# A change to a kernel

A Trainium2 kernel in raw Bass. Each change is traced through the code before it is run; then its result is given, and at the end why.

## The inputs

From the reference program:

~~~python
D_MODEL = 1024
BATCH = 1
SEQ = 256
DEPTH = 1
DEC_BATCH = 8
DEC_SEQ = 8
PAST_LEN = 2048
PAGE_SIZE = 128
SSD_D_INNER = D_MODEL
SSD_HEADDIM = 64
SSD_HEADS = SSD_D_INNER // SSD_HEADDIM
SSD_GROUPS = 2
SSD_STATE = 128
SSD_CONV = 4
SSD_CHUNK = 128
SSD_CONV_DIM = SSD_D_INNER + 2 * SSD_GROUPS * SSD_STATE
S5_WIDTH = D_MODEL
S5_GROUP = 16
S5_GROUPS = S5_WIDTH // S5_GROUP
S5_STATE = 64
IN_PROJ_SPLITS = (
    SSD_D_INNER,
    SSD_D_INNER + SSD_CONV_DIM,
    SSD_D_INNER + SSD_CONV_DIM + SSD_HEADS,
    SSD_D_INNER + SSD_CONV_DIM + SSD_HEADS + S5_WIDTH,
    SSD_D_INNER + SSD_CONV_DIM + SSD_HEADS + S5_WIDTH + D_MODEL,
)
IN_PROJ_DIM = SSD_D_INNER + SSD_CONV_DIM + SSD_HEADS + S5_WIDTH + 2 * D_MODEL
MEM_LEN = 256
MEM_HEADS = 4
MEM_HEAD_DIM = D_MODEL // MEM_HEADS
MOE_GROUPS = 4
MOE_EXPERTS_PER_GROUP = 8
MOE_TOP_K = 2
MOE_D_FF = D_MODEL // 2
NORM_EPS = 1e-6
kernel_name = 'hybrid_ssd_s5_memxattn_hmoe_step'
~~~

The reference program's inputs, by name, type and shape:

~~~text
x_prompt: float32 [1, 256, 1024]
x_sample: float32 [8, 8, 1024]
state_conv: float32 [1, 8, 3, 1536]
state_ssd: float32 [1, 8, 16, 64, 128]
state_s5_re: float32 [1, 8, 64, 64]
state_s5_im: float32 [1, 8, 64, 64]
cache_mem_k: float32 [1, 8, 256, 4, 256]
cache_mem_v: float32 [1, 8, 256, 4, 256]
mem_prompt: float32 [1, 256, 1024]
norm_mix_g: float32 [1, 1024]
w_in: float32 [1, 1024, 5648]
conv_w: float32 [1, 4, 1536]
conv_b: float32 [1, 1536]
ssd_dt_bias: float32 [1, 16]
ssd_a_log: float32 [1, 16]
ssd_d: float32 [1, 16]
ssd_norm_g: float32 [1, 1024]
w_ssd_branch: float32 [1, 1024, 1024]
s5_lambda_re: float32 [1, 64, 64]
s5_lambda_im: float32 [1, 64, 64]
s5_log_step: float32 [1, 64]
s5_b_re: float32 [1, 64, 64, 16]
s5_b_im: float32 [1, 64, 64, 16]
s5_c_re: float32 [1, 64, 16, 64]
s5_c_im: float32 [1, 64, 16, 64]
s5_d: float32 [1, 1024]
w_glu: float32 [1, 1024, 2048]
b_glu: float32 [1, 2048]
w_mix_out: float32 [1, 1024, 1024]
norm_mem_q_g: float32 [1, 1024]
norm_mem_kv_g: float32 [1, 1024]
w_mem_q: float32 [1, 1024, 1024]
w_mem_k: float32 [1, 1024, 1024]
w_mem_v: float32 [1, 1024, 1024]
w_mem_o: float32 [1, 1024, 1024]
norm_ffn_g: float32 [1, 1024]
w_router_group: float32 [1, 1024, 4]
b_router_group: float32 [1, 4]
w_router_expert: float32 [1, 1024, 32]
b_router_expert: float32 [1, 32]
w_exp_gate: float32 [1, 4, 8, 1024, 512]
w_exp_up: float32 [1, 4, 8, 1024, 512]
w_exp_down: float32 [1, 4, 8, 512, 1024]
norm_final_g: float32 [1024]
~~~

## The kernel

This version passes the check below. Parts that the changes do not touch are left out, as marked.

~~~python
from contextlib import ExitStack
import concourse.bass as bass
from concourse import mybir
F32 = mybir.dt.float32
F32R = mybir.dt.float32r
I32 = mybir.dt.int32
ACT = mybir.ActivationFunctionType
ALU = mybir.AluOpType
AX = mybir.AxisListType
P = 128
D = 1024
KT = D // P
NP, NS = 256, 64
T = NP + NS
# ... lines 15 to 17 left out
CD = 1536
CT = CD // P
HEADS, HD = 16, 64
# ... lines 21 to 24 left out
NG, NE, TOPF = 4, 8, 512
EPS = 1e-6
# ... lines 27 to 80 left out
Q = LS
NCK = T // Q
PCK = NP // Q
HST = NST // 2
COL = {"z": 0, "xbc": D, "dt": D + CD, "u5": D + CD + HEADS, "ga": D + CD + HEADS + D, "gb": D + CD + HEADS + 2 * D}
V_MIX, V_SSD, V_Q, V_KV, V_FFN, V_D5, V_GLU, V_CW, V_CB = 0, 8, 16, 24, 32, 40, 48, 64, 112
BLOCKS = (
    [(f"u5{i}", "w_in", COL["u5"] + BLK * i) for i in range(2)]
    + [(f"mk{i}", "w_mem_k", BLK * i) for i in range(2)]
    + [(f"mv{i}", "w_mem_v", BLK * i) for i in range(2)]
    + [(f"xbc{i}", "w_in", COL["xbc"] + BLK * i) for i in range(3)]
    + [(f"z{i}", "w_in", COL["z"] + BLK * i) for i in range(2)]
    + [(f"ga{i}", "w_in", COL["ga"] + BLK * i) for i in range(2)]
    + [("gb0", "w_in", COL["gb"])]
    + [(f"sb{i}", "w_ssd_branch", BLK * i) for i in range(2)]
    + [("gb1", "w_in", COL["gb"] + BLK)]
    + [("gv0", "w_glu", 0), ("gg0", "w_glu", D), ("gv1", "w_glu", BLK), ("gg1", "w_glu", D + BLK)]
# ... lines 98 to 114 left out
LATE = {5: ["dtT"], 7: ["dt3"], 9: ["cs"]}
def plan():
# ... lines 117 to 120 left out
    j += [f"u5{m}" for m in range(6, KT)]
    j += ["s5h", "cvs"]
    j += [f"ct{q}" for q in range(4)]
# ... lines 124 to 134 stand in the diff
    j.append("z2")
    j += [f"ecs{q}" for q in range(4)]
    for c in range(NC):
        j += [f"tr{c}0", f"tr{c}1", f"tb{c}", f"cb{c}"]
    j += [f"cs{hd}" for hd in range(4)]
    j += ["s00", "s01", "h00a", "h00b"]
    for t in range(KT):
        if t + 2 < KT:
            j += [f"cs{2 * t + 4}", f"cs{2 * t + 5}"]
        j.append(f"yi{t}")
        if t < KT - 1:
# ... lines 146 to 153 stand in the diff
    for u in range(4):
        j += [f"mx{u}{c}" for c in range(NC - (u == 3))]
        if u:
# ... lines 157 to 159 left out
    for k in range(NB):
        if k < NB - 1:
            j.append(f"sc{k + 1}")
        j.append(f"pt{k}")
        if k:
            j.append(f"ot{k - 1}")
        j.append(f"sp{k}")
        if k < NB - 1:
            j += [f"kt{k + 1}{i}" for i in range(4)]
        j.append(f"ao{k}")
    j.append(f"ot{NB - 1}")
# ... lines 171 to 182 left out
SEMS = (
    "ld_vec ld_par ld_x ld_mem ld_small ld_s5 ld_b ld_st0 ld_st1 ld_st2 ld_st3 ld_k0 ld_k1 ld_k2 ld_v0 ld_v1 ld_v2 ld_h ld_fin "
    "dve act pool consts rows ss var rs0 xn s5w s5c s5par bmat btab rtab rot hprev sls ctab kbd xc convout "
    "u5_out u5_in "
    "zs dtx sp_e dt_ready cs_in wdec etot bblk zf ze csm mt y_done ysq yr yn glu_used "
    "whi wlo hn_hi hn_lo yb_hi yb_lo u5_hi u5_lo mrg_hi mrg_lo q_hi q_lo ao_hi ao_lo diag rsb ssq rsn tn wrg nmax prn nmax_s pexp_s sb_full ob_full osb zeroed lgT rt_lg nm rt_a rt_e rt_m rt_d rt_x window npass "
    "raw_rest unit_done half_done hg rsf fys sil hid sel selw side4 side5 side6 side7 got4 got5 got6 got7 y_a y_b pass_done fy "
        "out_kv out_s5 out_st0 out_st1 out_st2 out_st3 out_hl ss_fin out_y out_y0"
).split()
def layer(nc, a, o):
    ctx = ExitStack()
    with ctx:
        def sb(name, shape, dt=F32):
            return ctx.enter_context(nc.sbuf_tensor(name, shape, dt))
        def sem(name):
            return ctx.enter_context(nc.semaphore(name))
        ring_at = (nc.sbuf_base + 31) // 32 * 32
        ring = sb("ring", [P, RING * 4096])
        work_at = (nc.sbuf_base + 31) // 32 * 32
        work = sb("work", [P, 23820])
# ... lines 203 to 225 left out
        ident = sb("ident", [P, P])
        ones = sb("ones", [P, P])
        upto = sb("upto", [P, P])
        before = sb("before", [P, P])
        upto_s = sb("upto_s", [NS, NB, LS])
        same_s = sb("same_s", [NS, NB, LS])
# ... lines 232 to 238 stand in the diff
            for d in dims:
                n *= d
            at = early_at[0]
            early_at[0] += n
            return view(early[:, at:at + n], dims)
        lpow = of_early(2, Q + 1, NST)
        slp = of_early(2, NST)
        vec = sb("vec", [P, 124])
        lam = of_early(104)
# ... lines 248 to 254 stand in the diff
        alog = of_early(HEADS)
        cst = of_early(CT, 3 * NB)
        last3 = of_early(CT, 27)
        ss = sb("ss", [P, 5])
        ssp = sb("ssp", [P, NC, 4])
        g2 = sb("g2", [P, KT])
        var = sb("var", [P, 5])
        rs0 = sb("rs0", [P, 5])
        tab = sb("tab", [P, 1])
        rs1 = sb("rs1", [P, 5])
        rs = sb("rs", [P, 5])
        comb = sb("comb", [P, NC, NE])
        np_i = sb("np_i", [P, 1], I32)
        win = sb("win", [P, 10])
        ranks = sb("ranks", [P, ES])
        psum = [ctx.enter_context(nc.psum_tensor(f"bank{i}", [P, 512], F32)) for i in range(8)]
# ... lines 271 to 275 left out
        def bank(job):
            return psum[BANK[job][0]]
        def got(eng, job):
            b, turn = BANK[job]
            eng.wait_ge(full[b], turn + 1)
        def done(eng, job):
            b, turn = BANK[job]
            eng.wait_ge(free[b], turn + 1)
        def emptied(ins, job):
            ins.then_inc(free[BANK[job][0]], 1)
# ... lines 286 to 293 left out
        xt = r(0, NC, D)
        hnT = w(0, KT, T)
        u5T = w(2560, Q, KT, NCK)
# ... lines 297 to 317 left out
        yT = [view(ring[:, 21504 + 1024 * i:22528 + 1024 * i], (Q, 4, 2, S5K)) for i in range(2)]
        sls = view(ring[:, 24064:24576], (2, NB * NST))
        kbd = [view(ring[:, 17408:21504], (4, Q, P)), w(13056, 4, Q, P)]
# ... lines 321 to 359 left out
        dtS = w(19584, T)
        zT = view(ring[:, 8192:8192 + KT * T], (KT, T))
        ysq = w(9216, KT, T)
        yv, yr0, yr1, rb = (w(21376 + 320 * i, T) for i in range(4))
# ... lines 364 to 391 left out
        tT = [w(18296 + T * k, T) for k in range(KT - 1)] + [w(8704, T)]
# ... lines 393 to 395 left out
        lgT = w(6144, T)
# ... lines 397 to 414 left out
        fy = [w(1024 * i, D) for i in range(NC)]
# ... lines 416 to 428 left out
        def _(sp):
# ... lines 430 to 446 left out
            def small(dst, src, sem_):
                sp.dma_start(dst, src).then_inc(s[sem_], 16)
# ... lines 449 to 459 left out
            for ri, name in enumerate(("s5_b_re", "s5_b_im")):
                small(bnat[:, ri], a[name][0].rearrange("(s h) n k -> (h n) s k", h=2), "ld_b")
            load_block(1)
            for ri, name in enumerate(("state_s5_re", "state_s5_im")):
                small(st_nat[:, ri], a[name][0].rearrange("(r b) (s h) n -> (b s) r (h n)", r=2, h=2), "ld_s5")
            small(cv_nat[0:3 * NB], a["state_conv"][0].rearrange("b t n -> (b t) n"), "ld_s5")
            for ri, name in enumerate(("s5_c_re", "s5_c_im")):
# ... lines 467 to 473 stand in the diff
            small(alog[:, :], a["ssd_a_log"].to_broadcast([P, HEADS]), "ld_small")
            small(rbias[:, 0:NG], a["b_router_group"].to_broadcast([P, NG]), "ld_small")
            small(rbias[:, NG:], a["b_router_expert"].to_broadcast([P, NG * NE]), "ld_small")
            small(g2[:, :], a["norm_ffn_g"][0].rearrange("(p k) -> p k", p=P), "ld_small")
            done(sp, "u57")
            sp.dma_start(scr, u5T.rearrange("p j t c -> p (j t c)")).then_inc(s["u5_out"], 16)
            load_block(BIDX["mk1"])
            sp.wait_ge(s["u5_out"], 16)
            for j in range(Q):
                sp.dma_start(ug[S5K * j:S5K * (j + 1)], scr.rearrange("(g k) (j f) -> j k g f", k=S5K, j=Q)[j]).then_inc(
# ... lines 484 to 490 stand in the diff
                    sp.wait_ge(s["out_s5"], 128)
                if t == 4:
# ... lines 493 to 512 left out
            sp.dma_start(gfin[1], g_final[:, BLK:D].to_broadcast([P, BLK])).then_inc(s["ld_fin"], 16)
# ... lines 514 to 534 left out
            def left(m):
# ... lines 536 to 552 left out
                elif at == "wT":
                    sp.wait_ge(s["lgT"], 1)
# ... lines 555 to 568 left out
            sp.wait_ge(s["fy"], 2)
            sp.dma_start(o["yp"][0, 0:P], fy[0]).then_inc(s["out_y0"], 16)
            sp.wait_ge(s["fy"], 3)
            sp.dma_start(o["yp"][0, P:NP, 0:BLK], fy[1][:, 0:BLK]).then_inc(s["out_y0"], 16)
        @block.gpsimd
        def _(pool):
            n = [0]
            def q(ins):
                n[0] += 1
                ins.then_inc(s["pool"], 1)
                pool.wait_ge(s["pool"], n[0])
# ... lines 580 to 582 left out
            for v, c in ((ident, 0.0), (ones, 1.0), (upto, 1.0), (before, 1.0), (half2, 0.0)):
# ... lines 584 to 589 left out
            keep(ident[:, :], [[-1, P]], 0, 1, 1.0, ALU.not_equal)
            keep(upto[:, :], [[1, P]], 0, -1, 0.0)
            keep(before[:, :], [[1, P]], -1, -1, 0.0)
            keep(upto_s[:, :, :], [[LS, NB], [1, LS]], 0, -1, 0.0)
            keep(upto_s[:, :, :], [[-LS, NB], [0, LS]], 0, 1, 0.0)
            keep(same_s[:, :, :], [[-LS, NB], [0, LS]], 0, 1, 0.0)
# ... lines 596 to 601 stand in the diff
            pool.wait_ge(s["ss"], 4)
            pool.memset(rot[:, 0, :, 0:1], 1.0)
            q(pool.memset(rot[:, 1, :, 0:1], 0.0))
# ... lines 605 to 617 left out
            pool.wait_ge(s["ld_small"], 16 * 8)
            pool.tensor_tensor(wr[:, :, :], wr[:, :, :], vec[:, V_FFN:V_FFN + KT].unsqueeze(2).to_broadcast([P, KT, NG + NG * NE]),
# ... lines 620 to 623 left out
            for ri in range(2):
# ... lines 625 to 628 left out
                ins = pool.tensor_tensor(out, out, sin[:, ri, :, PCK:NCK].rearrange("p s b -> p b s"), ALU.add)
# ... lines 630 to 658 left out
        def _(act):
            n = [0]
            def q(ins):
                n[0] += 1
                ins.then_inc(s["act"], 1)
                act.wait_ge(s["act"], n[0])
# ... lines 665 to 677 left out
            act.wait_ge(s["consts"], 1)
# ... lines 679 to 716 left out
            def states_back(i):
# ... lines 718 to 722 left out
                for ri in range(2):
                    ins = act.activation(hprev[:, ri, sts, PCK:NCK], h0s[:, ri, :, sts].rearrange("p b s -> p s b"), ACT.Copy)
                ins.then_inc(s["hprev"], 1)
            for job in STAGE:
# ... lines 727 to 737 left out
                else:
                    if m == 0:
                        act.wait_ge(s["rtab"], 1)
                    emptied(act.activation(sin[:, :, 4 * m:4 * m + 4], bank(job)[:, 0:8 * NCK].rearrange(
# ... lines 742 to 758 left out
            for m in range(CT):
                conv_in(m)
                if m == 2:
                    states_back(1)
                    act.wait_ge(s["sls"], 1)
                if m >= 2:
# ... lines 765 to 771 stand in the diff
                    act.wait_ge(s["dtx"], 1)
                    q(act.activation(dtl, dte, ACT.Exp))
                    act.activation(dtl, dtl, ACT.Ln, bias=1.0).then_inc(s["sp_e"], 1)
            conv_silu(CT - 2)
# ... lines 776 to 782 stand in the diff
                    emptied(act.activation(yT[ft % 2][0:NCK, :, :, h_], bank(job)[0:NCK, :].rearrange(
                        "p (s q k) -> p q s k", s=4, q=Q), ACT.Copy), job)
            chunk_states(0)
            chunk_states(1)
            for ft in range(KT):
                job = f"fy{ft}"
                got(act, job)
                emptied(act.activation(u5T[:, :, ft], bank(job)[:, 0:T].rearrange("p (j c) -> p j c", j=Q), ACT.Copy), job)
# ... lines 791 to 836 left out
            def rest_z(m):
                act.wait_ge(s["zf"], m - 2)
                act.activation(zT[:, m], psum[6 + (m - 3) % 2][:, 0:T], ACT.Copy).then_inc(s["ze"], 1)
# ... lines 840 to 856 left out
            def split_unit(u):
                if u < UNITS:
                    n = SPLIT0 + u // 2
                    act.wait_ge(w_in_sem[n % STAT_SLOTS], loads(n))
                    if u >= 2:
                        got(act, UNIT_LAST[u - 2])
                    act.activation(uhi[u % 2], unit_raw(u), ACT.Copy).then_inc(s["whi"], 1)
            got(act, "yi7")
            split_unit(0)
# ... lines 866 to 868 left out
            for k in range(KT):
                act.activation(hn_hi[:, k], hnT[:, k], ACT.Copy).then_inc(s["hn_hi"], 1)
            split_unit(1)
# ... lines 872 to 879 left out
            for m in range(KT):
                act.wait_ge(s["y_done"], m + 1)
                act.activation(ysq[:, m], y[:, m], ACT.Square).then_inc(s["ysq"], 1)
            act.wait_ge(s["out_st2"], 32)
            act.wait_ge(s["out_st3"], 32)
            for m in range(KT):
# ... lines 886 to 891 stand in the diff
                    for k in range(KT):
                        act.wait_ge(s["yn"], k + 1)
                        act.activation(yb_hi[:, k], y[:, k], ACT.Copy).then_inc(s["yb_hi"], 1)
                got(act, f"ga{m}")
                emptied(act.activation(mrg[:, m], bank(f"ga{m}")[:, 0:T], ACT.Tanh, scale=0.5), f"ga{m}")
            def gate_b(m):
                got(act, f"gb{m}")
                emptied(act.activation(thB[m], bank(f"gb{m}")[:, 0:T], ACT.Tanh, scale=0.5), f"gb{m}")
            for m in range(4):
                if m % 2 == 0:
                    split_unit(unit_of("gb0") + m // 2 + 1)
                gate_b(m)
            for i in range(4):
                split_unit(unit_of("sb0") + i + 1)
            for m in range(4, KT):
                if m % 2 == 0:
# ... lines 908 to 914 stand in the diff
                act.activation(mrg_hi[:, m], mrg[:, m], ACT.Copy).then_inc(s["mrg_hi"], 1)
            for m in range(KT):
                if m % 4 == 0:
                    if m:
                        act.wait_ge(s["glu_used"], m)
                    for k in range(m, m + 4):
                        if k % 2 == 0:
                            split_unit(unit_of(f"gv{m // 4}") + (k - m) // 2 + 1)
# ... lines 923 to 925 left out
                if m % 2 == 0:
                    split_unit(unit_of(f"gg{m // 4}") + m % 4 // 2 + 1)
# ... lines 928 to 944 left out
            for i in range(3):
                split_unit(unit_of("mx0") + i + 1)
# ... lines 947 to 951 left out
            split_unit(unit_of("q0"))
# ... lines 953 to 979 left out
            def sample_exps(b):
                act.wait_ge(s["nmax_s"], b + 1)
                act.activation(spr[b % 2], psum[6][:, 0:MEM], ACT.Exp, bias=satt[:, b % 2, 0:1],
# ... lines 983 to 1008 left out
            def features(k):
                got(act, f"ft{k}")
                emptied(act.activation(tT[k], bank(f"ft{k}")[:, 0:T], ACT.Copy), f"ft{k}")
            for i in range(3):
                if i < 2:
                    split_unit(unit_of("o0") + i + 2)
# ... lines 1015 to 1021 left out
            features(5)
            unit_squares("o", 4 * NC, 3, 2)
# ... lines 1024 to 1030 stand in the diff
                act.activation(tn[0:R, c], h[0:R, c].rearrange("p (q k) -> p k q", k=KT), ACT.Copy, scale=rs[0:R, c:c + 1]).then_inc(
                    s["tn"], 1)
            act.wait_ge(s["rt_a"], 1)
            act.activation(rt[:, 2, :, 0:NG], rt[:, 1, :, 0:NG], ACT.Exp).then_inc(s["rt_e"], 1)
# ... lines 1035 to 1037 left out
            with act.Fori(0, npass) as rr:
                def side(item):
                    b, n_ = USE[item]
                    act.wait_ge(s[f"side{b}"], rr * USES[b] + (n_ + 1))
                    return psum[b]
# ... lines 1043 to 1053 left out
                def gated(i):
# ... lines 1055 to 1057 left out
                    act.activation(gs, psum[0][:, :], ACT.Silu).then_inc(s["sil"], 1)
# ... lines 1059 to 1066 left out
                def outputs(i):
# ... lines 1068 to 1070 left out
                    act.activation(ysb[:, 0:BLK], psum[2][:, :], ACT.Copy).then_inc(s["y_a"], 1)
# ... lines 1072 to 1100 left out
            act.dma_start(o["ys"].rearrange("b l d -> (b l) d"), fy[NC - 1][0:NS]).then_inc(s["out_y"], 16)
            act.wait_ge(s["fy"], 4)
            act.dma_start(o["yp"][0, P:NP, BLK:D], fy[1][:, BLK:D]).then_inc(s["out_y"], 16)
        @block.tensor
        def _(pe):
            at = [0]
            def take(job):
                assert PLAN[at[0]] == job, (PLAN[at[0]], job)
                at[0] += 1
                b, turn = BANK[job]
                if turn:
                    pe.wait_ge(free[b], turn)
                return psum[b]
            def end(ins, job):
                ins.then_inc(full[BANK[job][0]], 1)
            def tr(out, in_, rows=P):
                return nc.tensor.transpose(out, in_, ident[0:rows, 0:rows])
# ... lines 1118 to 1137 left out
            pe.wait_ge(s["consts"], 1)
# ... lines 1139 to 1202 left out
            def chunk_in(i):
# ... lines 1204 to 1209 left out
                for st in range(4 * i, 4 * i + 4):
                    for ri in range(2):
                        for h_ in range(2):
                            c0 = NCK * (4 * ri + st % 4)
                            ins = nc.tensor.matmul(b[64 * h_:64 * h_ + 64, c0:c0 + NCK], bT[:, st % HST, ri, 64 * h_:64 * h_ + 64],
                                                   ug[:, 2 * (st % 4) + h_, NCK * (st // 4):NCK * (st // 4 + 1)],
                                                   start=True, stop=True)
                end(ins, f"hi{i}")
            for job in STAGE:
# ... lines 1219 to 1225 left out
                elif kind == "bt":
                    b = take(job)
                    pe.wait_ge(s["btab"], m // 8 + 1)
                    for k in range(2):
                        for ri in range(2):
                            st = 2 * m + k
                            ins = tr(b[:, P * (2 * k + ri):P * (2 * k + ri + 1)],
# ... lines 1233 to 1237 left out
            al = [ones[:, :], ones[:, :], same_s[:, :, :].rearrange("p b l -> p (b l)")]
            for m in range(CT):
                proj("xbc", m, hnT, T)
                if m == 5:
# ... lines 1242 to 1255 stand in the diff
                    pe.wait_ge(s["dt_ready"], 1)
                    for c in range(NC):
                        R = ROWS[c]
                        nc.tensor.matmul(b[0:R, HEADS * c:HEADS * (c + 1)], up[c], dtA[0:R, c], start=True, stop=True)
                        ins = nc.tensor.matmul(b[0:R, 48 + HEADS * c:48 + HEADS * (c + 1)], al[c], dtA[0:R, c],
                                               start=True, stop=True)
                    end(ins, "cs")
            def chunk_out(ft):
# ... lines 1264 to 1266 left out
                for st in range(4 * ft, 4 * ft + 4):
                    for ri in range(2):
                        for h_ in range(2):
                            half = slice(64 * h_, 64 * h_ + 64)
                            ins = nc.tensor.matmul(bs[h_][0:NCK, P * (st % 4):P * (st % 4 + 1)], hprev[half, ri, st],
# ... lines 1272 to 1275 left out
            def taps(i):
                b = take(f"kk{i}")
                for st in range(HST * i, HST * (i + 1)):
                    k, f = st % 4, st // 4 % 4
                    for ri in range(2):
                        ins = nc.tensor.matmul(b[32 * k:32 * k + 32, P * f:P * (f + 1)],
                                               bx[:, ri, st].rearrange("p h k -> p (h k)"),
                                               ctab[i][:, st % HST, ri, 1:Q + 1].rearrange("p q k -> p (q k)"),
                                               start=(ri == 0), stop=(ri == 1))
                end(ins, f"kk{i}")
            def chunk_sum(ft):
# ... lines 1287 to 1309 stand in the diff
                    for j in range(4):
                        ins = tr(b[:, P * j:P * (j + 1)], kT[:, 4 * hf + j, P * m:P * (m + 1)])
                    end(ins, f"ko{m}{hf}")
            proj("z", 0, hnT, T)
            b = take("s5o0")
            for ri in range(2):
                ins = tr(b[0:NST, P * ri:P * (ri + 1)], slp[:, ri])
# ... lines 1317 to 1319 left out
            for ri in range(2):
                for k in range(2):
                    ins = tr(b[:, P * (2 * ri + k):P * (2 * ri + k + 1)], sls[:, ri, P * k:P * (k + 1)])
            end(ins, "s5o1")
            proj("z", 1, hnT, T)
            pe.wait_ge(s["convout"], CT)
            for i in range(3):
                b = take(f"nc{i}")
                for j in range(4):
                    ins = tr(b[0:27, P * j:P * (j + 1)], last3[:, 4 * i + j])
# ... lines 1330 to 1332 left out
            for c in range(NC):
                R, c0 = ROWS[c], HEADS * (NC + c - 1)
                for i in range(4):
                    ins = nc.tensor.matmul(b[32 * i:32 * i + 32, P * c:P * c + R], dtf[0:R, c0:c0 + 2 * HEADS], up[c],
                                           start=True, stop=True)
            end(ins, "cumT")
            proj("z", 2, hnT, T)
            done(pe, "cumT")
            bs = [take(f"ecs{i}") for i in range(4)]
            for k in range(2):
                for i in range(4):
                    rows, hd = slice(32 * i, 32 * i + 32), 32 * i + 16 + 2 * (2 * i + k)
                    for q_ in range(2):
                        ins = nc.tensor.matmul(bs[i][64 * q_:64 * q_ + 64, 192 * k:192 * (k + 1)],
                                               ident[rows, hd + q_:hd + q_ + 1].to_broadcast([32, HD]), cumT[rows, P:T],
# ... lines 1348 to 1379 left out
            def decays(t):
                bs = [take(f"cs{hd}") for hd in (2 * t, 2 * t + 1)]
                for b, hd in zip(bs, (2 * t, 2 * t + 1)):
                    r0 = 32 * (hd % 4)
# ... lines 1384 to 1438 left out
            for i in range(2):
                b = take(f"hl{i}")
                for j in range(4):
                    ins = tr(b[:, P * j:P * (j + 1)], hl[:, P * (4 * i + j):P * (4 * i + j + 1)])
# ... lines 1443 to 1464 left out
            def tok_split(kind, i, c, hi_, lo_):
                job = f"{kind}{i}{c}"
# ... lines 1467 to 1477 stand in the diff
            pe.wait_ge(s["yb_lo"], KT)
            for m in range(KT):
                proj_split("sb", m, yb_hi, yb_lo)
            for m in range(4, KT):
                proj_split("gb", m, hn_hi, hn_lo)
# ... lines 1483 to 1487 left out
            def rows_in(k):
                b = take(f"fq{k}")
                for c in range(NC):
                    done(pe, f"mx{k // 2}{c}")
                    ins = tr(b[:, P * c:P * c + ROWS[c]], h[0:ROWS[c], c, P * k:P * (k + 1)], ROWS[c])
# ... lines 1493 to 1575 left out
            for k in range(NB):
# ... lines 1577 to 1581 left out
                for i in range(2):
                    ins = tr(b[:, P * i:P * (i + 1)], pr[k % 2][:, P * i:P * (i + 1)])
# ... lines 1584 to 1588 left out
                for i in range(2):
                    ins = tr(b[:, P * i:P * (i + 1)], spr[k % 2][:, P * i:P * (i + 1)])
# ... lines 1591 to 1605 left out
                for h_ in range(MH):
                    for i in range(2):
                        ins = nc.tensor.matmul(psum[7][32 * h_:32 * h_ + LS, 0:MD], spT[k % 2][:, i, 32 * h_:32 * h_ + LS],
# ... lines 1609 to 1613 left out
            def features(k):
                b = take(f"ft{k}")
                for c in range(NC):
                    done(pe, f"o{k // 2}{c}")
                    ins = tr(b[:, P * c:P * c + ROWS[c]], h[0:ROWS[c], c, P * k:P * (k + 1)], ROWS[c])
                end(ins, f"ft{k}")
            def logits(k):
# ... lines 1621 to 1627 stand in the diff
            for i in range(4):
                for c in range(NC):
                    if i == 0:
# ... lines 1631 to 1647 left out
            logits(6)
            logits(7)
            b = take("lg")
# ... lines 1651 to 1657 stand in the diff
                for _ in range(n):
                    nc.tensor.matmul(psum[7][:, :], ones[:, :], h[:, 0, 0:BLK], start=True, stop=True)
            busy(6)
            pe.wait_ge(s["rt_m"], 1)
            nx = NG * NE
            nc.tensor.matmul(b[:, 0:NC * nx], before[:, :], moh[:, :, NG:], start=True, stop=False)
            for c in range(NC - 1):
                ins = nc.tensor.matmul(b[:, nx * (c + 1):NC * nx], ones[:, :],
                                       moh[:, c:c + 1, NG:].to_broadcast([P, NC - 1 - c, nx]), start=False, stop=(c == NC - 2))
            end(ins, "rk")
            for c in range(NC):
                R = ROWS[c]
                ins = nc.tensor.matmul(psum[7][:, 0:nx], ones[0:R, :], moh[0:R, c, NG:], start=(c == 0), stop=(c == NC - 1))
# ... lines 1671 to 1676 left out
            with pe.Fori(0, npass) as rr:
                def side(item):
# ... lines 1679 to 1681 left out
                    return psum[b]
# ... lines 1683 to 1793 left out
        def _(dve):
            n = [0]
            def q(ins):
                n[0] += 1
                ins.then_inc(s["dve"], 1)
                dve.wait_ge(s["dve"], n[0])
            TT, TS, STT = dve.tensor_tensor, dve.tensor_scalar, dve.scalar_tensor_tensor
            def root(use, cols=slice(0, NC)):
                TS(var[:, cols], ss[:, cols], 1.0 / D, EPS, ALU.mult, ALU.add).then_inc(s["var"], 1)
# ... lines 1803 to 1815 left out
            dve.wait_ge(s["consts"], 1)
# ... lines 1817 to 1824 left out
            TS(var[:, 0:NC], ss[:, 0:NC], 1.0 / D, EPS, ALU.mult, ALU.add).then_inc(s["var"], 1)
# ... lines 1826 to 1829 left out
            TS(hglu[:, :], vec[:, V_GLU + KT:V_GLU + 2 * KT], 0.5, None, ALU.mult).then_inc(s["s5w"], 1)
# ... lines 1831 to 1850 left out
            TS(redc, redc, PI, -PI, ALU.min, ALU.max).then_inc(s["s5w"], 1)
# ... lines 1852 to 1862 left out
            def scaled(c):
                TS(xn[c], memraw[:, c], rs[:, NC + c:NC + c + 1], None, ALU.mult).then_inc(s["xn"], 1)
# ... lines 1865 to 1955 left out
            for ri in range(2):
                for h_ in range(2):
                    TS(bx[:, ri, :, h_], bb[:, ri], half2[:, h_:h_ + 1], None, ALU.mult).then_inc(s["bmat"], 1)
# ... lines 1959 to 2001 left out
            for m in range(CT):
                conv(m)
                if m == 7:
                    got(dve, "dt3")
                    dve.wait_ge(s["ld_small"], 16 * 8)
                    TT(dtx[:, 0:2], bank("dt3")[:, 0:32].rearrange("p (c n) -> p c n", c=2),
                       dtb[:, :].unsqueeze(1).to_broadcast([P, 2, HEADS]), ALU.add)
                    emptied(TT(dtx[0:NS, 2], bank("dt3")[0:NS, 32:48], dtb[0:NS, :], ALU.add), "dt3")
                    done(dve, "dt3")
                    q(TS(dtm, dtx, -1.0, None, ALU.mult))
                    TT(dte, dtx, dtm, ALU.min).then_inc(s["dtx"], 1)
                if m == 8:
                    dve.wait_ge(s["dtx"], 1)
                    q(TS(dtm, dtx, 0.0, None, ALU.max))
                    dve.wait_ge(s["sp_e"], 2)
                    q(TT(dt_, dtm, dtl, ALU.add))
                    STT(out=dtA, in0=dt_, scalar=-1.0, in1=anegb.unsqueeze(1).to_broadcast([P, NC, HEADS]),
# ... lines 2019 to 2027 left out
            def block_taps(ft):
                job = f"kk{ft // 4}"
                if ft % 4 == 0:
                    got(dve, job)
                out = kbd[ft // 4][:, ft % 4].rearrange("p q (g k) -> p q g k", g=8)
                tap = bank(job)[:, P * (ft % 4):P * (ft % 4 + 1)].rearrange("p (q k) -> p q k", q=Q)
                mask = sel16[:, :, :].rearrange("p a b -> p (a b)")
                ins = TT(out, tap.unsqueeze(2).to_broadcast([P, Q, 8, S5K]),
                         mask.unsqueeze(1).unsqueeze(3).to_broadcast([P, Q, 8, S5K]), ALU.mult)
                if ft % 4 == 3:
                    emptied(ins, job)
                    done(dve, job)
                else:
                    q(ins)
# ... lines 2042 to 2049 stand in the diff
                R = ROWS[c]
                for i in range(2):
                    job = f"tr{c}{i}"
# ... lines 2053 to 2109 left out
            def split_unit(u):
                if u < UNITS:
                    dve.wait_ge(s["whi"], u + 1)
                    TT(ulo[u % 2], unit_raw(u), uhi[u % 2].bitcast(F32), ALU.subtract).then_inc(s["wlo"], 1)
# ... lines 2114 to 2116 left out
            split_unit(0)
            dve.wait_ge(s["zf"], 5)
            for k in range(KT):
                low("hn", (hn_hi, hn_lo), hnT, lambda x: x[:, k], k + 1)
            split_unit(1)
            dve.wait_ge(s["zs"], 1)
            for m in range(KT):
                TT(y[:, m], y[:, m], zT[:, m], ALU.mult).then_inc(s["y_done"], 1)
# ... lines 2125 to 2131 stand in the diff
            q(TT(yr1, yr1, yv, ALU.mult))
            q(TS(yr1, yr1, -0.5, 1.5, ALU.mult, ALU.add))
            q(TT(rb, yr0, yr1, ALU.mult))
# ... lines 2135 to 2141 stand in the diff
            split_unit(6)
            for m in range(KT):
                if m % 2 == 0:
                    split_unit(unit_of("sb0") + m // 2 + 1)
                got(dve, f"sb{m}")
                done(dve, f"ga{m}")
                emptied(STT(out=mrg[:, m], in0=mrg[:, m], scalar=1.0, in1=bank(f"sb{m}")[:, 0:T], op0=ALU.add, op1=ALU.mult),
                        f"sb{m}")
            done(dve, "sb7")
            split_unit(unit_of("gb1", 1))
            low("u5", (u5_hi, u5_lo), u5T, lambda x: x, 1)
            split_unit(unit_of("gv0", 0))
            for m in range(KT):
                if m % 4 == 0:
                    for i in range(2):
                        split_unit(unit_of(f"gv{m // 4}") + i + 1)
                if m % 2 == 0:
                    split_unit(unit_of(f"gg{m // 4}") + m % 4 // 2 + 1)
# ... lines 2160 to 2193 left out
            TS(var[:, 0:NC], ss[:, 0:NC], 1.0 / D, EPS, ALU.mult, ALU.add).then_inc(s["var"], 1)
# ... lines 2195 to 2203 left out
            dve.memset(psum[7][:, :], 0.0).then_inc(s["zeroed"], 1)
# ... lines 2205 to 2220 left out
            def minus_max(v, src, name):
                q(dve.reduce_max(v[:, 3:4], src[:, 0:MEM], AX.X))
                TS(v[:, 0:1], v[:, 3:4], -1.0, None, ALU.mult).then_inc(s[name], 1)
            def normalized(k):
# ... lines 2225 to 2227 left out
                TS(pr[k % 2], pr[k % 2], v[:, 2:3], None, ALU.mult).then_inc(s["prn"], 1)
# ... lines 2229 to 2245 left out
            for k in range(NB):
# ... lines 2247 to 2259 left out
                TS(oS, psum[7][:, 0:MD], v[:, 2:3], None, ALU.mult).then_inc(s["osb"], 1)
# ... lines 2261 to 2285 left out
            TS(var[:, 0:NC], ss[:, 0:NC], 1.0 / D, EPS, ALU.mult, ALU.add).then_inc(s["var"], 1)
# ... lines 2287 to 2313 left out
            TT(rt[:, 1, :, 0:NG], lgG, wide(top(0), NG), ALU.subtract).then_inc(s["rt_a"], 1)
# ... lines 2315 to 2345 left out
            TS(np_i[:, :], rt[:, 21, 0, 0:1], 1.0, None, ALU.add).then_inc(s["npass"], 1)
            npass = passes(dve)
            with dve.Fori(0, npass) as rr:
# ... lines 2349 to 2367 left out
                def next_window():
                    TS(ranks[:, :], ranks[:, :], float(ES), None, ALU.add).then_inc(s["window"], 1)
# ... lines 2370 to 2384 left out
                def outputs(i):
# ... lines 2386 to 2388 left out
                    dve.tensor_copy(ysb[:, BLK:D], psum[3][:, :]).then_inc(s["y_b"], 1)
# ... lines 2390 to 2438 left out
                STT(out=var[:, 0:NC], in0=ssp[:, :, 1], scalar=1.0 / D, in1=var[:, 0:NC], op0=ALU.mult, op1=ALU.add).then_inc(s["var"], 1)
                dve.wait_ge(s["rs0"], rr + 5)
            newton(slice(0, NC), "rsf")
            for c in range(NC - 1):
                R = ROWS[c]
                for i in range(2):
                    v = slice(BLK * i, BLK * (i + 1))
                    STT(out=fy[c][0:R, v], in0=h[0:R, c, v], scalar=rs[0:R, c:c + 1], in1=gfin[i][0:R], op0=ALU.mult,
                              op1=ALU.mult).then_inc(s["fy"], 1)
# ... lines 2448 to 2476 left out
~~~

## The check

Each version is built for the chip and then run in the instruction-level simulator with its race detector on. The run must end, and the outputs must be finite and agree with the reference within bounds. A version can fail by a data race, a semaphore race, a deadlock, NaN or inf, wrong values, a read of memory that it has not written, or a refusal by the build. The simulator fills memory that was never written with NaN and refuses most reads of bytes that still belong to an earlier tile.

## Change 1, to the kernel above

~~~diff
--- before.py
+++ after.py
@@ -124,11 +124,13 @@
     j += STAGE
     for m in range(CT):
         j += [f"xbc{m}"] + LATE.get(m, [])
-    j += ["ye0", "yo0", "ye1", "yo1", "kk0", "kk1"]
+    j += ["ye0", "yo0", "ye1", "yo1", "kk0"]
     for ft in range(KT):
-        j.append(f"fy{ft}")
+        j += [f"fy{ft}", f"ty{ft}"]
         if ft + 2 < KT:
             j += [f"ye{ft + 2}", f"yo{ft + 2}"]
+        if ft == 0:
+            j.append("kk1")
     j += ["ko00", "ko01", "ko10", "ko11"]
     j += ["z0", "s5o0", "s5o1", "z1"] + [f"nc{q}" for q in range(3)]
     j += ["cumT"]
@@ -146,8 +148,8 @@
             j += [f"h0{t + 1}a", f"h0{t + 1}b"]
         j += [f"yx{t}", f"ns{t}a", f"ns{t}b"]
     j += ["s10", "s11", "hl0", "hl1"]
-    j += [f"ga{m}" for m in range(4)] + ["ssy"]
-    j += [f"ga{m}" for m in range(4, KT)] + [f"gb{m}" for m in range(4)]
+    j += [f"ga{m}" for m in range(4)] + ["ss4", "ga4", "ssy"]
+    j += [f"ga{m}" for m in range(5, KT)] + [f"gb{m}" for m in range(4)]
     j += [f"sb{m}" for m in range(KT)] + [f"gb{m}" for m in range(4, KT)]
     for h in range(2):
         j += [f"gv{m}" for m in range(4 * h, 4 * h + 4)] + [f"gg{m}" for m in range(4 * h, 4 * h + 4)]
@@ -232,7 +234,9 @@
         iota = sb("iota", [P, P + 1])
         half2 = sb("half2", [P, 2])
         sel16 = sb("sel16", [P, 4, 2])
-        early = sb("early", [P, 2092])
+        fold4 = sb("fold4", [P, HEADS])
+        fold2 = sb("fold2", [P, NG + NG * NE])
+        early = sb("early", [P, 2220])
         early_at = [0]
         def of_early(*dims):
             n = 1
@@ -248,7 +252,7 @@
         hglu = sb("hglu", [P, KT])
         e = sb("e", [P, 8, 2, NST])
         s5p = sb("s5p", [P, 16, NST])
-        wdt = of_early(KT, HEADS)
+        wdt = of_early(KT, 2 * HEADS)
         wr = sb("wr", [P, KT, NG + NG * NE])
         rbias = sb("rbias", [P, NG + NG * NE])
         dtb = of_early(HEADS)
@@ -467,7 +471,8 @@
                 for h_ in range(2):
                     small(cnat[:, ri, :, h_], a[name][0].rearrange("(t i) k n -> (i k) t n", i=8), "ld_s5")
             load_block(BIDX["mk0"])
-            small(wdt[:, :, :], a["w_in"][0][:, COL["dt"]:COL["dt"] + HEADS].rearrange("(k p) n -> p k n", p=P), "ld_small")
+            sp.wait_ge(s["consts"], 1)
+            small(wdt[:, :, 0:HEADS], a["w_in"][0][:, COL["dt"]:COL["dt"] + HEADS].rearrange("(k p) n -> p k n", p=P), "ld_small")
             small(wr[:, :, 0:NG], a["w_router_group"][0].rearrange("(k p) n -> p k n", p=P), "ld_small")
             small(wr[:, :, NG:], a["w_router_expert"][0].rearrange("(k p) n -> p k n", p=P), "ld_small")
             small(dtb[:, :], a["ssd_dt_bias"].to_broadcast([P, HEADS]), "ld_small")
@@ -484,7 +489,7 @@
                     s["u5_in"], 16)
             for n in range(BIDX["mv0"], BIDX["z1"] + 1):
                 load_block(n)
-            got(sp, "fy7")
+            got(sp, "ty7")
             done(sp, "s5o1")
             for t in range(KT):
                 if t == 2:
@@ -596,6 +601,11 @@
             keep(same_s[:, :, :], [[LS, NB], [0, LS]], LS - 1, -1, 0.0)
             keep(sel16[:, :, :], [[-32, 4], [-16, 2]], 0, 1, 0.0)
             keep(sel16[:, :, :], [[32, 4], [16, 2]], 15, -1, 0.0)
+            q(pool.tensor_copy(fold4[:, :], ident[:, 0:HEADS]))
+            for i in range(1, 4):
+                q(pool.tensor_tensor(fold4[:, :], fold4[:, :], ident[:, 32 * i:32 * i + HEADS], ALU.add))
+            q(pool.tensor_tensor(fold2[:, :], ident[:, 0:NG + NG * NE], ident[:, 64:64 + NG + NG * NE], ALU.add))
+            pool.memset(wdt.rearrange("p k n -> p (k n)"), 0.0)
             q(pool.memset(half2[0:64, 0:1], 1.0))
             pool.memset(half2[64:128, 1:2], 1.0).then_inc(s["consts"], 1)
             pool.wait_ge(s["s5par"], 1)
@@ -765,7 +775,7 @@
                     conv_silu(m - 2)
                 if m == 5:
                     got(act, "dtT")
-                    emptied(act.activation(dtS[0:HEADS], bank("dtT")[0:HEADS, 0:T], ACT.Copy), "dtT")
+                    emptied(act.activation(dtS, bank("dtT")[:, 0:T], ACT.Copy), "dtT")
                 if m == 8:
                     act.wait_ge(s["ld_small"], 16 * 8)
                     act.activation(anegb, alog[:, :], ACT.Exp).then_inc(s["sp_e"], 1)
@@ -776,7 +786,7 @@
             conv_silu(CT - 1)
             def chunk_states(ft):
                 if ft >= 2:
-                    got(act, f"fy{ft - 2}")
+                    got(act, f"ty{ft - 2}")
                 for h_, c in enumerate("eo"):
                     job = f"y{c}{ft}"
                     got(act, job)
@@ -886,6 +896,9 @@
                 if m % 2 == 0 and m:
                     split_unit(unit_of("ga0") + m // 2 + 1)
                 if m == 4:
+                    got(act, "ss4")
+                    emptied(act.activation(yr1, bank("ss4")[:, 0:T], ACT.Copy), "ss4")
+                if m == 5:
                     done(act, "ssy")
                     act.activation(yr0, yv, ACT.Sqrt).then_inc(s["yr"], 1)
                 if m == 6:
@@ -908,7 +921,7 @@
                     split_unit(unit_of("gb1") + m // 2 - 1)
                 gate_b(m)
                 if m == 4:
-                    done(act, "fy7")
+                    done(act, "ty7")
                     act.activation(u5_hi, u5T, ACT.Copy).then_inc(s["u5_hi"], 1)
             def merged_hi(m):
                 act.wait_ge(s["glu_used"], m + 1)
@@ -1024,7 +1037,7 @@
             root(3)
             features(7)
             act.wait_ge(s["lgT"], 1)
-            act.activation(lgT[0:NG + NG * NE], psum[6][0:NG + NG * NE, 0:T], ACT.Copy).then_inc(s["rt_lg"], 1)
+            act.activation(lgT[0:64 + NG + NG * NE], psum[6][0:64 + NG + NG * NE, 0:T], ACT.Copy).then_inc(s["rt_lg"], 1)
             act.wait_ge(s["rsn"], 1)
             for c in range(NC):
                 R = ROWS[c]
@@ -1242,14 +1255,15 @@
                     b = take("dtT")
                     pe.wait_ge(s["ld_small"], 16 * 8)
                     for k in range(KT):
-                        ins = nc.tensor.matmul(b[0:HEADS, 0:T], wdt[:, k], hnT[:, k], start=(k == 0), stop=(k == KT - 1))
+                        r0 = 32 * (k % 4)
+                        ins = nc.tensor.matmul(b[r0:r0 + 32, 0:T], wdt[:, k], hnT[:, k], start=(k < 4), stop=(k >= 4))
                     end(ins, "dtT")
                 if m == 7:
                     b = take("dt3")
                     done(pe, "dtT")
                     for c in range(NC):
                         R = ROWS[c]
-                        ins = tr(b[0:R, HEADS * c:HEADS * (c + 1)], dtS[0:HEADS, P * c:P * c + R], HEADS)
+                        ins = nc.tensor.matmul(b[0:R, HEADS * c:HEADS * (c + 1)], dtS[:, P * c:P * c + R], fold4[:, :], start=True, stop=True)
                     end(ins, "dt3")
                 if m == 9:
                     b = take("cs")
@@ -1287,23 +1301,25 @@
                 b = take(f"fy{ft}")
                 pe.wait_ge(s["kbd"], ft + 1)
                 for d in range(Q):
-                    nc.tensor.matmul(b[:, NCK * d:T], kbd[ft // 4][:, ft % 4, Q - 1 - d], u5T[:, 0:Q - d, ft],
-                                     start=(d == 0), stop=False)
+                    ins = nc.tensor.matmul(b[:, NCK * d:T], kbd[ft // 4][:, ft % 4, Q - 1 - d], u5T[:, 0:Q - d, ft],
+                                     start=(d == 0), stop=(d == Q - 1))
+                    if d == Q - 1:
+                        end(ins, f"fy{ft}")
+                b = take(f"ty{ft}")
                 done(pe, f"ye{ft}")
                 done(pe, f"yo{ft}")
                 for i in range(Q):
-                    ins = nc.tensor.matmul(b[:, NCK * i:NCK * (i + 1)], yT[ft % 2][0:NCK, Q - 1 - i].rearrange("p s h k -> p (s h k)"),
-                                           ident[0:NCK, 0:NCK],
-                                           start=False, stop=(i == Q - 1))
-                end(ins, f"fy{ft}")
+                    ins = tr(b[:, NCK * i:NCK * (i + 1)], yT[ft % 2][0:NCK, Q - 1 - i].rearrange("p s h k -> p (s h k)"), NCK)
+                end(ins, f"ty{ft}")
             chunk_out(0)
             chunk_out(1)
             taps(0)
-            taps(1)
             for ft in range(KT):
                 chunk_sum(ft)
                 if ft + 2 < KT:
                     chunk_out(ft + 2)
+                if ft == 0:
+                    taps(1)
             for m in range(2):
                 for hf in range(2):
                     b = take(f"ko{m}{hf}")
@@ -1467,11 +1483,16 @@
                 end(tok_part(kind, i, c, hi_, lo_, take(job), 0, KT), job)
             for m in range(KT):
                 if m == 4:
-                    b = take("ssy")
+                    b = take("ss4")
                     pe.wait_ge(s["ysq"], KT)
                     for k in range(KT):
-                        ins = nc.tensor.matmul(b[:, 0:T], ones[:, :], ysq[:, k], start=(k == 0), stop=(k == KT - 1))
-                    end(ins, "ssy")
+                        r0 = 32 * (k % 4)
+                        ins = nc.tensor.matmul(b[r0:r0 + 32, 0:T], ones[:, 0:32], ysq[:, k], start=(k < 4), stop=(k >= 4))
+                    end(ins, "ss4")
+                if m == 5:
+                    b = take("ssy")
+                    done(pe, "ss4")
+                    end(nc.tensor.matmul(b[:, 0:T], ones[:, :], yr1, start=True, stop=True), "ssy")
                 proj_split("ga", m, hn_hi, hn_lo, "hn_lo" if m == 0 else None)
             for m in range(4):
                 proj_split("gb", m, hn_hi, hn_lo)
@@ -1621,7 +1642,8 @@
                 done(pe, f"ft{k}")
                 if k == 0:
                     pe.wait_ge(s["osb"], NB)
-                ins = nc.tensor.matmul(psum[6][0:NG + NG * NE, 0:T], wr[:, k], tT[k], start=(k == 0), stop=(k == KT - 1))
+                r0 = 64 * (k % 2)
+                ins = nc.tensor.matmul(psum[6][r0:r0 + NG + NG * NE, 0:T], wr[:, k], tT[k], start=(k < 2), stop=(k >= KT - 2))
                 if k == KT - 1:
                     ins.then_inc(s["lgT"], 1)
             pe.wait_ge(s["wrg"], 1)
@@ -1651,7 +1673,8 @@
             pe.wait_ge(s["rt_lg"], 1)
             for c in range(NC):
                 R = ROWS[c]
-                ins = tr(b[0:R, 64 * c:64 * c + NG + NG * NE], lgT[0:NG + NG * NE, P * c:P * c + R], NG + NG * NE)
+                ins = nc.tensor.matmul(b[0:R, 64 * c:64 * c + NG + NG * NE], lgT[0:64 + NG + NG * NE, P * c:P * c + R],
+                                       fold2[0:64 + NG + NG * NE, :], start=True, stop=True)
             end(ins, "lg")
             b = take("rk")
             def busy(n=1):
@@ -2042,8 +2065,17 @@
                 own = kbd[ft // 4][:, ft % 4, Q - 1]
                 STT(out=own, in0=ident[:, :], scalar=vec[:, V_D5 + ft:V_D5 + ft + 1], in1=own, op0=ALU.mult, op1=ALU.add)\
                     .then_inc(s["kbd"], 1)
+            def chunk_outputs(ft):
+                done(dve, f"fy{ft}")
+                got(dve, f"ty{ft}")
+                v = u5T[:, :, ft]
+                emptied(TT(v, v, bank(f"ty{ft}")[:, 0:T].rearrange("p (j c) -> p j c", j=Q), ALU.add), f"ty{ft}")
+            for ft in range(5):
+                block_taps(ft)
             for ft in range(KT):
-                block_taps(ft)
+                chunk_outputs(ft)
+                if ft + 5 < KT:
+                    block_taps(ft + 5)
             dve.wait_ge(s["wdec"], 1)
             q(TT(wend, wend, dt_, ALU.mult))
             for c in range(NC):
@@ -2125,7 +2157,7 @@
             split_unit(2)
             split_unit(3)
             got(dve, "ssy")
-            emptied(TS(yv, bank("ssy")[:, 0:T], 1.0 / D, EPS, ALU.mult, ALU.add), "ssy")
+            emptied(TS(yv, bank("ssy")[:, 0:T], 1.0 / (32 * D), EPS, ALU.mult, ALU.add), "ssy")
             dve.wait_ge(s["yr"], 1)
             q(dve.reciprocal(yr0, yr0))
             q(TT(yr1, yr0, yr0, ALU.mult))
@@ -2135,7 +2167,8 @@
             for m in range(KT):
                 STT(out=y[:, m], in0=y[:, m], scalar=vec[:, V_SSD + m:V_SSD + m + 1], in1=rb, op0=ALU.mult, op1=ALU.mult)\
                     .then_inc(s["yn"], 1)
-            split_unit(4)
+                if m == 3:
+                    split_unit(4)
             for m in range(KT):
                 low("yb", (yb_hi, yb_lo), y, lambda x: x[:, m], m + 1)
             split_unit(5)
~~~

### Trace

1. Hunks in order.
- `plan()`: `kk1` moves after the first sum; a `ty{ft}` follows each `fy{ft}`; `ss4` is added before `ga4`, with `ssy` after `ga4`.
- New `fold4` [128,16] and `fold2` [128,36]; `early` 2092→2220; `wdt` becomes (8,32).
- SP waits `consts`, then loads `wdt[:, :, 0:HEADS]`; later `got(sp, "ty7")`.
- Pool builds the folds and zeroes `wdt`.
- ACT: full-height `dtS`, `ty` wait in `chunk_states`, `yr1` from `ss4`, `done ty7`, `lgT` rows 0:100.
- PE: column-tiled dtT, ss4 and logits; folding matmuls; split `fy`/`ty`.
- DVE: `chunk_outputs`, 5-ahead `block_taps`, 1/(32·D), earlier `split_unit(4)`.

2. `early` size. `wdt` grows from 8·16=128 to 8·32=256 words, and 2220−2092=128. It fits. The new SBUF is 64+144+512=720 bytes per partition. `RING` is not printed, so the total cannot be formed.

3. Are the padding columns of `wdt` written before PE reads them? `pool.memset(wdt...)` covers all 256 words. It precedes `q(pool.memset(half2[0:64...` and the memset that does `.then_inc(s["consts"], 1)`. Each Q7 core runs its share in order, and completion needs all eight cores, so `consts`=1 implies the zeros landed. SP's `sp.wait_ge(s["consts"], 1)` orders the DMA after them. PE waits `ld_small` 16*8, and the count of eight small loads is unchanged. Nothing in Pool's printed code before `consts` waits for SP.

4. Folds. `fold4` sums `ident[:, 32*i:32*i+16]`, so row 32i+j maps to column j. Each step is under `q`, with a semaphore wait between. `fold2` has ones at rows 0..35 and 64..99, and rows 36..63 are zero. Pool touches SBUF only. PE's `consts` wait precedes use.

5. dtT. k=0 writes rows 0:32 with start, k=3 rows 96:128 with start, k=4 rows 0:32 accumulating, k=7 rows 96:128. Does a start wipe another group's bits? The Trainium skill's PSUM page says the zero region is the bank times the quadrants written; the four groups sit in four quadrants, so each start stays in its own. M=32 with start 0/32/64/96 is a legal column tile. All 128 rows are written, so the full-height copy to `dtS` reads nothing stale; rows 16..31 of each quadrant are zero. `dt3`: K=128, M=R, N=16 gives the sum over four partials. Whether other data shares work columns 19584..19903 on partitions 16..127 is in left-out lines; `w(19584, T)` reserves whole rows.

6. fy/ty values. `fy` covers 0:T at d=0 with start, then accumulates; at d=7, 40 columns, stop and `end`. `ty`: input `yT[...][0:40, Q-1-i]` is [40,128] and output [128,40] with `ident[0:40,0:40]`, eight slots of 40 columns filling 320. This is the former identity product. ACT copies `fy` to `u5T[:, :, ft]` after `got fy`, so PE's reads of that slice are over. DVE's in-place add waits `done(dve, fy)` and `got(dve, ty)`, takes one PSUM input, and shapes are [128,8,40] on both sides. `yT[ft % 2]` is refilled only after `got(act, ty{ft-2})`, the last reader. ACT's copy of `u5T` into `u5_hi` waits `done(act, "ty7")`; VectorE is FIFO, so earlier adds precede it.

7. Does PE's take order match? ye0 yo0 ye1 yo1 kk0; then fy0 ty0 ye2 yo2 kk1; fy1 ty1 ye3 yo3. The code does `chunk_sum(0)`, `chunk_out(2)`, `taps(1)`: equal.

8. Deadlock around kk1? DVE runs `block_taps(0..4)` before `chunk_outputs(0)`, and `block_taps(4)` needs `kk1`. `ty0` is emptied only afterwards, so no job from ye2 to kk1 may need ty0's bank. Counting jobs, only ye2, yo2 and kk1 lie after ty0; with eight rotating banks none returns to it. Then `kk1` is emptied at `block_taps(7)`, which follows `chunk_outputs(2)` and so needs ty2. Jobs after kk1: fy1 ty1 ye3 yo3 fy2 ty2 ye4 yo4. With eight banks, yo4 is the eighth and takes kk1's bank after ty2; seven also works, since ye4 follows ty2. Six in rotation would put ty2 itself on kk1's bank and stop. The `BANK` lines are left out; eight `psum` tensors exist, and the printed bypass use of 6 and 7 (`rest_z`) comes after z2. The eight added `ty` jobs also leave an eight-bank rotation in phase at z0.

9. kbd waits: fy5 needs `kbd`≥6, from `block_taps(5)` after `chunk_outputs(0)`; ty0 is long finished. No cycle. SP's `got ty7` follows every read of `yT` and `kbd`.

10. ss4/ssy. Each quadrant's 32 rows hold that quadrant's partial sum, repeated. Summing 128 rows of `yr1` gives 32 times the total, and `1.0 / (32 * D)` undoes it. ACT writes `yr1` at m=4; PE waits `done(pe, "ss4")`; DVE rewrites `yr1` after `got ssy` and `yr`. So all three are ordered. Earlier tenants of columns 22016..22335 are not printed.

11. Does ACT or DVE hang there? ACT m=4: split 3, got ss4, got ga4. PE: ss4, ga4, ssy. DVE: splits 2 and 3, got ssy, empties. ACT m=5: `done ssy`, yr. DVE then makes yn 1..4 and waits for `whi` 5, which ACT supplies at m=6 at the loop's top before its yn waits. Unit 4 needs ga5 finished, and PE issues ga5 right after ssy. Closed.

12. Logits. k even writes rows 0:36, k odd rows 64:100; quadrants {0,1} and {2,3} are disjoint. Starts are k=0,1. ACT then reads rows 0:100, so rows 36..63 are older contents of bank 6. Are they NaN? `rest_z` reads `psum[6][:, 0:T]`, so all 128 rows by 320 columns were written earlier, and later `psum[6][:, 0:MEM]` on all rows. The stale values are finite, and fold2's rows 36..63 are zero, so they contribute 0. The `lgT` increment rides k=7; matmuls finish in order, so k=6 is covered. `lg`: K=100, N=36, columns 64c, legal.

13. Weighing. Values, ordering and operands close on the printed lines. The riskiest new access is the read of `psum[6]` rows 36..63, closed by the zero rows of `fold2` and the earlier full-height writes. The remaining doubt is the unprinted bank rotation (D) and the unprinted tenants of the widened `dtS`, `lgT` and the earlier `yr1`. The forecast is that the version passes.

Verdict before the run: it passes the check (chance of passing: 77 in 100).

### Result

The version deadlocked.

~~~text
DeadlockException: Deadlock detected!
simulate(): machine quiescent with 8 timeline(s) still parked — deadlock:
  Core 0: PE waits for ACT, ACT waits for PE.
  The program has branches, so an instruction said to be still to come may never run.
  Core 0: PE is stuck at I-2809 (EventSemaphore, just before kernel.py:1130): free2 (Sem238) is 14 and must be >= 15. ACT I-990 (Activation, kernel.py:793) would add 1, but comes 6 instructions after I-980, where ACT is stuck; 48 more instructions would add to it.
  Core 0: ACT is stuck at I-980 (EventSemaphore, just before kernel.py:793): full2 (Sem232) is 15 and must be >= 16. PE I-2817 (Matmult, kernel.py:1130) would add 1, but comes 8 instructions after I-2809, where PE is stuck; 47 more instructions would add to it.
  Core 0: DVE is stuck at I-8083 (TensorTensor, kernel.py:2072): full2 (Sem232) is 15 and must be >= 16. PE I-2817 (Matmult, kernel.py:1130) would add 1, but comes 8 instructions after I-2809, where PE is stuck; 47 more instructions would add to it.
  Core 0: SP is stuck at I-117 (EventSemaphore, just before kernel.py:501): full2 (Sem232) is 15 and must be >= 19. PE I-2817 (Matmult, kernel.py:1130) would add 1, but comes 8 instructions after I-2809, where PE is stuck; 47 more instructions would add to it.
  Core 0: PL is stuck at I-659 (DMACopy, kernel.py:646): free0 (Sem236) is 16 and must be >= 20. ACT I-997 (Activation, kernel.py:793) would add 1, but comes 10 instructions after I-980, where ACT is stuck; 46 more instructions would add to it.
~~~

## Trying a fix

Step 8 named this stop: six rotating banks put `ty2` on `kk1`'s bank. SP's 19 against 16 on `full2` confirms six: 18 jobs over three turns. PE lacks `free2` 15, `kk1`'s release; DVE holds it behind `full2` 16. `block_taps(7)` must precede `chunk_outputs(2)`.

~~~diff
--- before.py
+++ after.py
@@ -2071,10 +2071,10 @@
                 v = u5T[:, :, ft]
                 emptied(TT(v, v, bank(f"ty{ft}")[:, 0:T].rearrange("p (j c) -> p j c", j=Q), ALU.add), f"ty{ft}")
-            for ft in range(5):
+            for ft in range(6):
                 block_taps(ft)
             for ft in range(KT):
                 chunk_outputs(ft)
-                if ft + 5 < KT:
-                    block_taps(ft + 5)
+                if ft + 6 < KT:
+                    block_taps(ft + 6)
             dve.wait_ge(s["wdec"], 1)
             q(TT(wend, wend, dt_, ALU.mult))
~~~

`block_taps(7)` now follows `chunk_outputs(1)`, so `kk1` is emptied once `ty1` is done and `ty2` can take its bank. No job up to `kk1` needs the bank of `ty0`, and later `ty` jobs follow `yo3`, `yo4`, `yo5`, `yo6` or `ty5`, all released in time. Counts and space stay. The unprinted tenants of the widened buffers and the rotation's shifted phase remain the risk. Chance of passing: 77 in 100.

The patched version passed the check.

The run confirms that `block_taps(7)` before `chunk_outputs(2)` ends the ring, and that nothing later in the plan fails with the shifted rotation (not run on a chip). The patch cures the fault and keeps every added job. It gives up one step of interleaving: `block_taps(5)` now precedes `chunk_outputs(0)`. The message names ACT's I-990 as an instruction that would add to `free2`. With six banks that is the copy of `yo5`, a later job of the same bank, while the release that `ty2` lacks is DVE's, in `block_taps(7)`. The six-bank rotation is inferred from the message, since the `BANK` lines are left out; no other printed place needs the mend.

## Why change 1 failed

The rule is that an engine must release a bank before its own wait for the job that reuses it. It comes from the `take` and `emptied` counters and DVE's in-order issue: the Trainium skill's PSUM page makes the VectorE queue strict FIFO. The old loop ran every `block_taps` without waiting for any sum, so `kk1` was always released. By these waits a chip would hang too (not run).

The trace in hindsight. Step 8 went wrong, though it reached the right case. It wrote that six banks "would put ty2 itself on kk1's bank and stop", then took eight because "eight `psum` tensors exist" and the bypass of banks 6 and 7 "comes after z2". A tensor that exists need not be in the rotation.

The printed code pointed to six. `rest_z` copies from `psum[6 + (m - 3) % 2]` under `zf` and `ze`, without `got` or `emptied`. `logits` writes `psum[6]`, `busy` writes `psum[7]`, and both bypass `take`. `rest_z` uses its two banks while planned jobs are still to come, which suggests that they do not rotate. The bypass alone does not prove it: the pass loop also uses `psum[0]`, `psum[2]` and `psum[3]` directly, and the messages show banks 0 and 2 under the counters. So six is an inference from this code, but it was a case to test.

The remark that the eight `ty` jobs leave an eight-bank rotation in phase does not apply: with six banks they shift it by two, and the patched version passed with that shift. Step 13 listed the rotation only as remaining doubt, although one plausible size was fatal.

To carry over. When a change adds jobs to a rotating PSUM plan and makes one engine both consume the new job and release an older bank, count the jobs from that older one over the banks that really rotate. Take that set from the map of jobs to banks, or test every plausible size where the map is not at hand. The release must precede that engine's wait for the job that reuses the bank.
